# A change to a kernel

A Trainium2 kernel in raw Bass. Each change is traced through the code before it is run; then its result is given, and at the end why.

## The inputs

From the reference program:

~~~python
D_MODEL = 1024
BATCH = 1
SEQ = 512
DEPTH = 1
CHUNK = 64
HEAD_DIM = 64
RWKV_HEADS = 8
D_RWKV = RWKV_HEADS * HEAD_DIM
DECAY_LORA = 64
ICLR_LORA = 64
DECAY_SCALE = 0.606531
GN_EPS = 64e-5
ATT_HEADS = 8
D_ATT = ATT_HEADS * HEAD_DIM
IDX_HEADS = 8
IDX_DIM = 64
TOPK_MAX = 256
Q_BLOCK = 128
NORM_EPS = 1e-6
N_RWKV_COLS = 3 * D_RWKV + DECAY_LORA + ICLR_LORA + D_RWKV
N_DSA_COLS = 3 * D_ATT + D_ATT + IDX_HEADS * IDX_DIM + IDX_DIM + IDX_HEADS
N_MERGE_COLS = 2 * D_MODEL
N_IN = N_RWKV_COLS + N_DSA_COLS + N_MERGE_COLS
RWKV_SPLITS = (D_RWKV, 2 * D_RWKV, 3 * D_RWKV, 3 * D_RWKV + DECAY_LORA,
               3 * D_RWKV + DECAY_LORA + ICLR_LORA)
DSA_SPLITS = (D_ATT, 2 * D_ATT, 3 * D_ATT, 4 * D_ATT,
              4 * D_ATT + IDX_HEADS * IDX_DIM,
              4 * D_ATT + IDX_HEADS * IDX_DIM + IDX_DIM)
_first_inputs = first_inputs
_narrow_inputs = first_inputs
GRID_W = 64
CTX_LEN = 256
D_MIX = D_MODEL
CONV_CH = D_MIX // 2
CONV_WIDTH = 31
def setup_inputs(seed=0):
    out = dict(first_inputs(seed))
    for name, value in second_inputs(seed + 1).items():
        if name != "x":
            out[name + "_2"] = value
    for name, value in third_inputs(seed + 2).items():
        if name != "x":
            out[name + "_3"] = value
    return out
def setup_inputs(seed=0):
    import zlib
    import numpy as np
    out = dict(_drawn_inputs(seed))
    spreads = {}
    factors = {'q_gain': 5.89,
     'k_gain': 7.6,
     'b_mod_2': 2.92,
     'norm_mix_g_2': 8.0,
     'conv_b_2': 7.84,
     'conv_ln_g_2': 8.0,
     'conv_ln_b_2': 8.0,
     'rpb_2': 8.0,
     'norm_ffn_g_2': 6.184}
    for name, (base, spread) in spreads.items():
        noise = np.random.default_rng([zlib.crc32(name.encode()), seed]).standard_normal(out[name].shape)
        drawn = base * np.exp(spread * noise) if base else spread * noise
        out[name] = jnp.asarray(drawn.astype(out[name].dtype))
    for name, factor in factors.items():
        out[name] = (out[name] * factor).astype(out[name].dtype)
    return out
~~~

## The kernel

This version passes the check below. Parts that the changes do not touch are left out, as marked.

~~~python
from contextlib import ExitStack
import numpy as np
import concourse.bass as bass
from concourse import mybir
F32 = mybir.dt.float32
ALU = mybir.AluOpType
ACT = mybir.ActivationFunctionType
AXX = mybir.AxisListType.X
MUL, ADD, SUB, MAX, MIN = ALU.mult, ALU.add, ALU.subtract, ALU.max, ALU.min
P = 128
T = 512
D = 1024
KD = D // P
TB = T // P
L = 256
HD = 64
BIG = 1e30
BANKS = 8
RING = 4
# ... lines 20 to 26 left out
        self.sem, self.total, self.base = sem, 0, 0
# ... lines 28 to 30 left out
    def at(self, n):
        return self.base + n
class Line:
    def __init__(self, eng, own):
        self.eng, self.own = eng, own
    def __call__(self, ins, sig=None, step=1):
        sig = sig or self.own
        ins.then_inc(sig.sem, step)
        sig.total += step
        self.eng.wait_ge(sig.sem, sig.total)
    def after(self, sig, n):
        self.eng.wait_ge(sig.sem, sig.at(n))
# ... lines 43 to 56 left out
MASKS = ["ident", "ones", "blk64", "mU16", "mL16", "mUoff", "mU", "mUI", "mLI", "bd", "adm", "iota", "win"]
def mask_arrays():
# ... lines 59 to 61 left out
    m = {
        "ident": row == col, "ones": np.ones((P, P), bool), "blk64": c64,
        "mU16": (row < col) & c16, "mL16": (row > col) & c16, "mUoff": (row < col) & c64 & ~c16,
        "mU": (row < col) & c64, "mUI": (row <= col) & c64, "mLI": (row >= col) & c64, "bd": c64,
        "iota": (col % 64 + 1) * np.ones((P, 1)),
# ... lines 67 to 70 left out
class Chip:
    def __init__(self, nc, ctx, arrays, plan):
        self.nc, self.ctx, self.A, self.plan = nc, ctx, arrays, plan
        def sb(name, shape, dt=F32):
            return ctx.enter_context(nc.sbuf_tensor(name, shape, dt))
        self.xT = sb("xT", [P, KD, T])
        self.hT = sb("hT", [P, KD, T])
        self.ring = sb("weight_ring", [P, RING, SLOT])
        self.W = sb("work", [P, 12, 2048])
        self.vec = sb("vectors", [P, NVEC])
        self.msk = sb("masks", [P, len(MASKS) * P])
        self.csil = sb("silu_of_conditions", [P, KD, 32])
        self.mstage = sb("modulation_rows", [P, 4, P])
        self.mod1 = sb("mod1", [P, 24])
        self.mod2 = sb("mod2", [P, 48, 2])
        self.sm = sb("small", [P, 192])
        self.eps = sb("eps", [P, 4])
# ... lines 88 to 94 stand in the diff
        self.loaded = [self.counter(f"weights_loaded{i}") for i in range(len(self.slots))]
        first = len(block1_plan(arrays) + block2_mixer_plan(arrays))
        self.slot_of = [(i - first) % len(self.slots) if first <= i < first + 12 * E_ else i % RING
                        for i in range(len(plan))]
        self.arrived = {}
        self.issued = 0
        self.used = 0
    def counter(self, name):
        if name not in self.S:
            self.S[name] = Counter(self.ctx.enter_context(self.nc.semaphore(name)))
        return self.S[name].rebase()
    def counters(self, *names):
        return [self.counter(n) for n in names]
    def v(self, name, i=0, n=None):
        a, w = AT[name]
        return self.vec[:, a + i:a + i + (n or 1)]
    def m(self, name):
        i = MASKS.index(name)
        return self.msk[:, i * P:(i + 1) * P]
    def m4(self, name):
        return self.m(name).unsqueeze(1).to_broadcast([P, 4, P])
    def slot(self, i, n=1, kt=None):
        a = self.W[:, i:i + n, :].rearrange("p s n -> p (s n)")
        return a.rearrange("p (k t) -> p k t", t=T)
# ... lines 119 to 123 left out
    def stream(self, sp, upto):
        upto = min(upto, len(self.plan))
        while self.issued < upto:
            i = self.issued
            if self.plan[i] is None:
                self.issued += 1
                continue
            sources, kt, c = self.plan[i]
            before = [j for j in range(i) if self.slot_of[j] == self.slot_of[i] and self.plan[j] is not None]
            if before:
                sp.wait_ge(*self.free_at[before[-1]])
            sig = self.loaded[self.slot_of[i]]
            dst = self.block_view(i)
            for src, c0, n in sources:
                sp.dma_start(dst[:, :, c0:c0 + n], src).then_inc(sig.sem, 16)
                sig.total += 16
            self.arrived[i] = (sig.sem, sig.total)
            self.issued += 1
    def block_view(self, i):
        _, kt, c = self.plan[i]
        return self.slots[self.slot_of[i]][:, 0:kt * c].rearrange("p (k c) -> p k c", k=kt)
    def block_wait(self, eng, i):
        eng.wait_ge(*self.arrived[i])
def blocks(w, c0, c1):
    kt = w.shape[0] // P
    width = min(SLOT // kt, 512)
    out = []
    for c in range(c0, c1, width):
        n = min(width, c1 - c)
        out.append(([(w[:, c:c + n].rearrange("(k p) c -> p k c", p=P), 0, n)], kt, n))
    return out
# ... lines 155 to 162 left out
def project(ch, nblocks, tiles, ahead=RING, extra_sync=None, vector_after=None, scalar_after=None,
            banks=BANKS, tensor_beside={}, vector_beside={}, scalar_beside={}, norm=None):
    nc = ch.nc
    first = ch.used
    R = banks
    ready, by_act, by_dve = ch.counters("tile_ready", "tile_scalar_done", "tile_vector_done")
    na = np.cumsum([t[5][0] is not None for t in tiles])
    nv = np.cumsum([t[5][1] is not None for t in tiles])
    def shape(t):
        b, kind, where, src, ntok, _ = t
# ... lines 173 to 180 left out
    for n, t in enumerate(tiles):
        if t[0] is not None:
            ch.free_at[first + t[0]] = (ready.sem, ready.at(n + 1))
    with nc.Block() as block:
        @block.sync
        def _(sp):
            if extra_sync:
                extra_sync(sp)
            ch.stream(sp, first + nblocks + ahead)
        @block.tensor
        def _(pe):
            last = -1
            tensor_beside.get(-1, nothing)(pe)
            for n, t in enumerate(tiles):
                b, kind, where, src, ntok, ev = t
                i = first + b if b is not None else None
                if b is not None and b != last:
                    ch.block_wait(pe, i)
# ... lines 199 to 206 left out
                if kind == "X":
                    pe.wait_ge(by_act.sem, by_act.at(int(na[where])))
                    ins = pe.transpose(bank[:, 0:P], src, ch.m("ident"))
                    ins.then_inc(ready.sem, 1)
# ... lines 211 to 214 left out
                _, kt, c = ch.plan[i]
# ... lines 216 to 233 left out
                ins.then_inc(ready.sem, 1)
# ... lines 235 to 237 left out
        def _(act):
            a = Line(act, ch.S["scalar_step"])
            if norm:
                norm.root(a, act)
                norm.add_shift(a, act)
            scalar_beside.get(-1, nothing)(a, act)
            for n, t in enumerate(tiles):
                if t[5][0] is not None:
                    m, f = shape(t)
                    a.after(ready, n + 1)
                    t[5][0](a, act, ch.ps[0:m, n % R, 0:f], by_act)
                scalar_beside.get(n, nothing)(a, act)
            if scalar_after:
                scalar_after(a, act)
        @block.vector
        def _(dve):
            v = Line(dve, ch.S["vector_step"])
            if norm:
                norm.scale(v, dve)
            vector_beside.get(-1, nothing)(v, dve)
            for n, t in enumerate(tiles):
                if t[5][1] is not None:
                    m, f = shape(t)
                    v.after(ready, n + 1)
                    if t[5][0] is not None:
                        v.after(by_act, int(na[n]))
                    t[5][1](v, dve, ch.ps[0:m, n % R, 0:f], by_dve)
                vector_beside.get(n, nothing)(v, dve)
            if vector_after:
                vector_after(v, dve)
    ch.used = first + nblocks
def weave(main, side):
    out = []
    for i in range(max(len(main), len(side))):
        out += [x[i] for x in (main, side) if i < len(x)]
    return out
def modulated(ch, tiles, nblocks, bands):
# ... lines 275 to 278 left out
    def turn_rows(i, m):
        dst, bias, first = bands[i]
# ... lines 281 to 304 left out
def inverse_root(a, act, out, src, scale, eps, done):
    a(act.activation(out, src, ACT.Ln, bias=eps, scale=scale))
    a(act.activation(out, out, ACT.Exp, scale=-0.5), done)
class Norm:
    def __init__(self, ch, src, dst, ntok, gain, shift, bank, sq, room, tag=""):
        self.ch, self.src, self.dst, self.n, self.gain, self.bias = ch, src, dst, ntok, gain, shift
        self.kt, self.bank = src.shape[1], ch.ps[:, bank, 0:ntok]
        self.sq, self.rstd, self.tmp = sq[:, :, 0:ntok], room[:, 0, 0:ntok], room[:, 1:3, 0:ntok]
        self.squares, self.sums, self.rooted, self.scaled, self.shifted = ch.counters(
            *[tag + n for n in ("norm_squares", "norm_sums", "norm_root", "norm_scaled", "norm_shifted")])
    def square(self, k):
        def part(a, act):
            if k >= 4:
                a.after(self.sums, k - 3)
            a(act.square(self.sq[:, k % 4, :], self.src[:, k, :]), self.squares)
        return part
    def sum(self, k):
        def part(pe):
            pe.wait_ge(self.squares.sem, self.squares.at(k + 1))
            pe.matmul(self.bank, self.ch.m("ones"), self.sq[:, k % 4, :], start=k == 0,
                      stop=k == self.kt - 1).then_inc(self.sums.sem, 1)
            self.sums.total += 1
        return part
# ... lines 328 to 345 left out
def finish_norm(ch, norm, then=None):
    with ch.nc.Block() as block:
        @block.scalar
        def _(act):
            a = Line(act, ch.S["scalar_step"])
            norm.root(a, act)
            norm.add_shift(a, act)
            for k in range(norm.kt if then else 0):
                norm.wait(act, k)
                then.square(k)(a, act)
        @block.vector
        def _(dve):
            norm.scale(Line(dve, ch.S["vector_step"]), dve)
        @block.tensor
        def _(pe):
            for k in range(norm.kt if then else 0):
                then.sum(k)(pe)
def seq(*parts):
    def run(*engine):
        for part in parts:
            part(*engine)
    return run
class Beside:
    def __init__(self):
        self.tensor, self.scalar, self.vector = {}, {}, {}
    def add(self, where, tensor=None, scalar=None, vector=None):
        place = int(np.floor(where))
        for parts, key, part in ((self.tensor, where, tensor), (self.scalar, place, scalar),
                                 (self.vector, place, vector)):
            if part:
                parts[key] = seq(parts[key], part) if key in parts else part
    def project(self, ch, nblocks, tiles, **options):
        project(ch, nblocks, tiles, tensor_beside=self.tensor, scalar_beside=self.scalar,
                vector_beside=self.vector, **options)
def beside_stream(norm, n0=0):
    vector_done = norm.ch.S["tile_vector_done"]
    def square(k):
        def part(a, act):
            a.after(vector_done, n0 + k + 1)
            norm.square(k)(a, act)
        return part
    kt = norm.kt
    scalar = {n0 + k: square(k) for k in range(kt)}
# ... lines 389 to 435 stand in the diff
    for b, (dst, first) in enumerate(outs):
        for j in range(1 if first == 12 else 4):
            t4 = tmp[:, len(tiles) % 4, :]
            one_mu, mu = ch.sm[:, 32 + first + j:33 + first + j], ch.v("mu", first + j)
            def part_a(a, act, ps, sig, t4=t4, one_mu=one_mu):
                a(act.activation(t4, ps, ACT.Identity, scale=one_mu, bias=ch.eps[:, 2:3]), sig)
            def part_v(v, dve, ps, sig, t4=t4, mu=mu, o=dst[:, j, :]):
                v(dve.tensor_copy(o[:, 0:1], t4[:, 0:1]))
                v(dve.scalar_tensor_tensor(o[:, 1:T], ps[:, 0:T - 1], mu, t4[:, 1:T], MUL, ADD), sig)
            tiles.append((b, "T", j * P, ch.hT, T, (part_a, part_v)))
    woven, n = modulated(ch, tiles, 5, bands2(ch, 0, 5))
# ... lines 447 to 453 stand in the diff
    th, keep, wup = (ch.slot(11)[:, i, :] for i in (1, 2, 3))
    kk, kka, key = ch.slot(4), ch.slot(6), ch.slot(7)
    before, cum, inverse = ch.slot(8), ch.slot(5), ch.slot(10)
    aux = ch.counter("aux_loaded")
    (sq_ready, th_ready, products, lora_out, roots, cum_ready, exps, cml_ready, bonus_in) = ch.counters(
        "key_square_ready", "tanh_ready", "prep_products", "lora_read", "roots_ready", "cum_ready",
        "exps_ready", "cml_ready", "bonus_in_ready")
    by_dve = ch.S["tile_vector_done"]
    def load(sp):
        for dst, src in ((wup[0:64, :], ch.A["w_up"]), (wup[64:128, :], ch.A["a_up"])):
            sp.dma_start(dst, src).then_inc(aux.sem, 16)
            aux.total += 16
    def product(pe, *args):
        pe.matmul(*args, start=True, stop=True).then_inc(products.sem, 1)
        products.total += 1
# ... lines 469 to 550 left out
def rwkv_transpose(ch):
    nc, ps = ch.nc, ch.ps
    pairs = [(ch.slot(6), ch.slot(9)), (ch.slot(7), ch.slot(10)), (ch.slot(2), ch.slot(11)),
             (ch.slot(4), ch.rslot(7))]
    turned, copied = ch.counters("turned", "turned_copied")
    with nc.Block() as block:
        @block.tensor
        def _(pe):
            for n in range(16):
                src = pairs[n // 4][0]
                if n >= 4:
                    pe.wait_ge(copied.sem, copied.at(n - 3))
                for j in range(4):
                    ins = pe.transpose(ps[:, n % 4, j * P:(j + 1) * P], src[:, j, (n % 4) * P:(n % 4 + 1) * P],
                                       ch.m("ident"))
                ins.then_inc(turned.sem, 1)
                turned.total += 1
        @block.scalar
        def _(act):
            a = Line(act, ch.S["scalar_step"])
            for n in range(16):
                a.after(turned, n + 1)
                a(act.copy(pairs[n // 4][1][:, n % 4, :], ps[:, n % 4, :]), copied)
def rwkv_within_chunks(ch):
    nc, ps = ch.nc, ch.ps
# ... lines 576 to 588 left out
    def steps(half):
        def gram(left, right):
            def f(b, s):
                h, rows, j = head(half, b)
# ... lines 593 to 596 left out
        def value(left):
            def f(b, s):
                h, _, _ = head(half, b)
# ... lines 600 to 613 left out
    with nc.Block() as block:
        @block.tensor
        def _(pe):
            n = 0
            for half in range(2):
                for left_right, how, _ in steps(half):
                    for b in range(4):
                        if n >= 4:
                            pe.wait_ge(evacuated.sem, evacuated.at(n - 3))
                        h, rows, j = head(half, b)
# ... lines 624 to 641 left out
        def _(dve):
            v = Line(dve, ch.S["vector_step"])
            n = 0
            for half in range(2):
                for left_right, how, out in steps(half):
                    for b in range(4):
                        h, rows, j = head(half, b)
# ... lines 649 to 669 left out
def rwkv_chain(ch):
    nc, ps = ch.nc, ch.ps
# ... lines 672 to 679 left out
    def read_state(c):
        def part(pe):
            s, rows = c // 2, slice(64 * (c % 2), 64 * (c % 2) + 64)
# ... lines 683 to 689 left out
    def write_state(c):
        def part(pe):
            s, rows = c // 2, slice(64 * (c % 2), 64 * (c % 2) + 64)
# ... lines 693 to 702 left out
    def update(v, dve):
        v(dve.memset(states[0], 0.0), s_ready)
        for c in range(8):
            s, rows = c // 2, slice(64 * (c % 2), 64 * (c % 2) + 64)
# ... lines 707 to 715 left out
    beside = Beside()
# ... lines 717 to 722 left out
    tiles = [(0, "N", s * P, ch.hT, T, copy_to(v_keys[:, s, :])) for s in range(4)]
    beside.project(ch, 1, tiles, banks=2, ahead=1)
def rwkv_output(ch):
    nc, ps = ch.nc, ch.ps
# ... lines 727 to 731 left out
    cen, sq = ch.slot(0), [ch.rpiece(9 + i) for i in range(4)]
    q, k = ch.slot(9), ch.slot(10)
    grams, masked, y_sum, y_out, sums, cen_out, sq_out, roots = ch.counters(
        "grams", "grams_masked", "y_sum", "y_out", "y_means", "y_centred", "y_squares", "y_roots")
    B0 = 2
    def pair_grams(j):
        def part(pe):
            for e in range(2):
                rows = slice(64 * e, 64 * e + 64)
# ... lines 741 to 753 left out
    def pair_output(j):
        def part(pe):
# ... lines 756 to 762 left out
            for e in range(2):
                rows, hc = slice(64 * e, 64 * e + 64), slice((2 * j + e) * HD, (2 * j + e + 1) * HD)
# ... lines 765 to 773 left out
    def mean(j):
        def part(pe):
            pe.wait_ge(y_out.sem, y_out.at(j + 1))
            pe.wait_ge(masked.sem, masked.at(16))
            pe.matmul(ps[:, B0 + j, :], ch.m("blk64"), yT[:, j, :], start=True, stop=True).then_inc(sums.sem, 1)
            sums.total += 1
        return part
    def square_mean(j):
        def part(pe):
            pe.wait_ge(sq_out.sem, sq_out.at(j + 1))
            pe.matmul(ps[:, B0 + j, :], ch.m("blk64"), sq[j], start=True, stop=True).then_inc(sums.sem, 1)
# ... lines 785 to 811 left out
    def square(a, act):
        for j in range(4):
            a.after(cen_out, j + 1)
            a(act.square(sq[j], cen[:, j, :]), sq_out)
# ... lines 816 to 820 left out
    beside = Beside()
# ... lines 822 to 829 left out
    tiles = [(3 * b, "T", j * P, ch.hT, T, copy_to(dst[:, j, :])) for b, dst in ((0, q), (1, k)) for j in range(4)]
    beside.project(ch, 4, tiles, banks=2, ahead=1)
def head_norm(ch, beside, places, tiles, mask, width, bank, sq, rt, eps_col=0):
    ps = ch.ps
    squares, sums, roots, normed = ch.counters("hn_squares", "hn_sums", "hn_roots", "hn_normed")
    def square(i):
        def part(a, act):
            if i >= 4:
                a.after(sums, i - 3)
            a(act.square(sq[:, i % 4, :], tiles[i][0]), squares)
        return part
    def total(i):
        def part(pe):
            pe.wait_ge(squares.sem, squares.at(i + 1))
            if i >= 2:
                pe.wait_ge(roots.sem, roots.at(i - 1))
            pe.matmul(ps[:, bank + i % 2, :], ch.m(mask), sq[:, i % 4, :], start=True, stop=True).then_inc(sums.sem, 1)
# ... lines 847 to 868 left out
class Attention:
    def __init__(self, ch, units, scale, bank, width, room, sinks=False):
        self.ch, self.units, self.scale, self.sinks = ch, units, scale, sinks
# ... lines 872 to 876 left out
        self.S = [wide[:, i * 768:(i + 1) * 768] for i in range(3)]
# ... lines 878 to 906 left out
    def tensor(self, i):
        def part(pe):
# ... lines 909 to 911 left out
            if 2 <= i < self.N + 2:
# ... lines 913 to 919 left out
                ins.then_inc(self.turned.sem, 1)
# ... lines 921 to 992 left out
    def spread(self, beside, places, first=0):
# ... lines 994 to 1000 left out
    tiles = [(0, "T", j * P, ch.hT, T, act_to(gate[:, j, :], ACT.Silu)) for j in range(4)]
    tiles += [(1, "T", j * P, ch.hT, T, copy_to(iq[:, j, :])) for j in range(4)]
    tiles += [(2, "T", 0, ch.hT, T, copy_to(ik[:, 0, :]))]
# ... lines 1004 to 1006 left out
    tiles, n = modulated(ch, tiles, 3, bands2(ch, 5, 10))
    beside = Beside()
# ... lines 1009 to 1011 left out
    beside.project(ch, n, tiles, banks=6)
def dsa_scores(ch):
    nc, ps = ch.nc, ch.ps
# ... lines 1015 to 1019 left out
    with nc.Block() as block:
        @block.tensor
        def _(pe):
            for i, (s, h) in enumerate(units):
                if i >= 4:
                    pe.wait_ge(relus.sem, relus.at(i - 3))
                rows, n = slice(64 * (h % 2), 64 * (h % 2) + 64), P * (s + 1)
                pe.matmul(ps[:, i % 4, 0:n], iq[rows, h // 2, s * P:(s + 1) * P], ik[rows, 0, 0:n],
                          start=True, stop=True).then_inc(dots.sem, 1)
                dots.total += 1
        @block.scalar
        def _(act):
            a = Line(act, ch.S["scalar_step"])
            for i, (s, h) in enumerate(units):
                a.after(dots, i + 1)
                if i >= 4:
                    a.after(added, i - 3)
                n = P * (s + 1)
                a(act.activation(rel[:, i % 4, 0:n], ps[:, i % 4, 0:n], ACT.Relu, scale=HD ** -0.5), relus)
        @block.vector
        def _(dve):
            v = Line(dve, ch.S["vector_step"])
            for i, (s, h) in enumerate(units):
                v.after(relus, i + 1)
                n = P * (s + 1)
                w = iw[:, 8 * s + h:8 * s + h + 1]
                if h == 0:
                    v(dve.tensor_scalar(score[:, s, 0:n], rel[:, i % 4, 0:n], w, None, MUL), added)
                else:
                    v(dve.scalar_tensor_tensor(score[:, s, 0:n], rel[:, i % 4, 0:n], w, score[:, s, 0:n], MUL, ADD),
                      added)
def dsa_select(ch):
    score, bias = ch.slot(8), ch.slot(7)
    best = ch.sm[:, 152:160]
    def run(v, dve):
        v(dve.tensor_copy(bias[:, 0, 0:P], ch.m("adm")))
        for s in range(1, 4):
            n = P * (s + 1)
            row = score[:, s, 0:n]
            v(dve.tensor_tensor(row[:, n - P:n], row[:, n - P:n], ch.m("adm"), ADD))
            for _ in range(P // 8):
# ... lines 1061 to 1064 left out
def dsa_attention(ch, tiles):
    q, k, v, gate, bias, out = (ch.slot(9), ch.slot(10), ch.slot(4), ch.slot(3), ch.slot(7), ch.slot(11))
    units = []
    for h in range(8):
        rows, j = slice(64 * (h % 2), 64 * (h % 2) + 64), h // 2
        for s in range(4):
            n = P * (s + 1)
            def close(line, dve, ps, sig, j=j):
                line(dve.tensor_tensor(out[:, j, :], ps, gate[:, j, :], MUL), sig)
            units.append(dict(
                q=q[rows, j, s * P:(s + 1) * P], keys=[(k[rows, j, 0:n], 0)],
                biases=[(bias[:, s, 0:n], 0, n)], plain=[], cols=n,
                values=[v[:, t, h * HD:(h + 1) * HD] for t in range(s + 1)],
                rows=rows, col=s * P, close=close if h % 2 == 1 and s == 3 else None))
    beside = Beside()
    att = Attention(ch, units, HD ** -0.5, bank=3, width=1, room=ch.slot(0, 2))
    att.spread(beside, [-1] * 3 + sorted(halves(0, 8) * 2))
# ... lines 1082 to 1090 stand in the diff
    rwkv_output(ch)
    dsa_projection(ch)
    dsa_scores(ch)
    ga = ch.slot(5, 2)
    project(ch, 2, [(b, "T", j * P, ch.hT, T, act_to(ga[:, 4 * b + j, :], ACT.Sigmoid)) for b in range(2)
                    for j in range(4)], vector_after=dsa_select(ch))
    merged, gb, y, yb, tmp = ga, ch.slot(0, 2), ch.slot(2), ch.slot(11), ch.slot(9)
    tiles = []
    for b in range(2):
        for j in range(4):
            def part(v, dve, ps, sig, n=4 * b + j):
                v(dve.tensor_tensor(merged[:, n, :], ps, ga[:, n, :], MUL), sig)
            tiles.append((b, "T", j * P, y, T, (None, part)))
    dsa_attention(ch, tiles)
    tiles = [(b, "T", j * P, ch.hT, T, act_to(gb[:, 4 * b + j, :], ACT.Sigmoid)) for b in range(2) for j in range(4)]
    for b in range(2):
        for j in range(4):
            def part(v, dve, ps, sig, n=4 * b + j):
# ... lines 1109 to 1115 stand in the diff
    for b in range(2):
        for j in range(4):
            def part(v, dve, ps, sig, n=4 * b + j):
                v(dve.scalar_tensor_tensor(ch.xT[:, n, :], ps, ch.mod1[:, 16 + n:17 + n], ch.xT[:, n, :], MUL, ADD), sig)
            tiles.append((b, "T", j * P, merged, T, (None, part)))
    ctxT, hcT = (ch.W[:, i, :].rearrange("p (k t) -> p k t", t=L) for i in (2, 11))
    norm = Norm(ch, ch.xT, ch.hT, T, [ch.sm[:, 24 + i:25 + i] for i in range(8)],
                [ch.mod2[:, i, 0:1] for i in range(8)], 7, ch.slot(0), ch.slot(10))
    context = Norm(ch, ctxT, hcT, L, [ch.sm[:, 32 + i:33 + i] for i in range(8)],
                   [ch.mod2[:, i, 1:2] for i in range(8)], 6, ch.slot(3), ch.slot(4), "context_")
    aux = ch.counter("aux_loaded")
    tensor, scalar = beside_stream(norm)
    def load(sp):
        sp.dma_start(ctxT, ch.A["ctxT"].rearrange("(k p) t -> p k t", p=P)).then_inc(aux.sem, 16)
        aux.total += 16
    def context_squares(a, act):
        a.after(aux, 16)
        seq(*[context.square(k) for k in range(8)])(a, act)
    tensor[2] = seq(tensor[2], *[context.sum(k) for k in range(8)])
    scalar[1] = seq(scalar[1], context_squares)
    scalar[2] = seq(scalar[2], context.root, context.add_shift)
    project(ch, 2, tiles, banks=6, extra_sync=load, tensor_beside=tensor, scalar_beside=scalar,
            vector_beside={2: context.scale})
# ... lines 1139 to 1151 stand in the diff
        @block.vector
        def _(dve):
            v = Line(dve, ch.S["vector_step"])
            for o, j, c, g in ((24, 8, 0, "norm_mix_g_2"), (32, 8, 1, "norm_mix_g_2"), (40, 32, 0, "norm_ffn_g_2")):
                v(dve.scalar_tensor_tensor(ch.sm[:, o:o + 8], ch.mod2[:, j:j + 8, c], 1.0, ch.v(g, 0, 8), ADD, MUL))
def conv_taps(ch, vpad, y):
    def run(v, dve):
        for j in range(4):
            for w in range(31):
                src, tap = vpad[:, j, w:w + T], ch.v("conv_w_2", 4 * w + j)
                if w == 0:
                    v(dve.tensor_scalar(y[:, j, :], src, tap, ch.v("conv_b_2", j), MUL, ADD))
                else:
                    v(dve.scalar_tensor_tensor(y[:, j, :], src, tap, y[:, j, :], MUL, ADD))
    return run
def conv_norm(ch, y, sq, room, bank):
    ps = ch.ps
    mean, rstd = room[:, 0, :], room[:, 1, :]
    sums, centred, squares, root, made = ch.counters("cn_sums", "cn_centred", "cn_squares", "cn_root", "cn_made")
    def total(pe):
        for j in range(4):
            ins = pe.matmul(ps[:, bank, :], ch.m("ones"), y[:, j, :], start=j == 0, stop=j == 3)
        ins.then_inc(sums.sem, 1)
        sums.total += 1
    def square_total(pe):
        for j in range(4):
            pe.wait_ge(squares.sem, squares.at(j + 1))
            ins = pe.matmul(ps[:, bank, :], ch.m("ones"), sq[:, j, :], start=j == 0, stop=j == 3)
        ins.then_inc(sums.sem, 1)
        sums.total += 1
    def centre(v, dve):
        v.after(sums, 1)
# ... lines 1184 to 1190 left out
    def square(a, act):
        for j in range(4):
            a.after(centred, j + 1)
            a(act.square(sq[:, j, :], y[:, j, :]), squares)
# ... lines 1195 to 1203 left out
def neighbourhood_attention(ch, y):
# ... lines 1205 to 1210 left out
    def load(sp):
        softened = att.softened
        for h in range(8):
            if h >= 2:
                sp.wait_ge(softened.sem, softened.at(4 * (h - 1)))
            sp.dma_start(tab[h % 2], ch.A["rpb"][:, h * 896:(h + 1) * 896]).then_inc(loaded.sem, 16)
            loaded.total += 16
            sp.wait_ge(loaded.sem, loaded.total)
    units = []
    for h in range(8):
        rows, j = slice(64 * (h % 2), 64 * (h % 2) + 64), h // 2
# ... lines 1222 to 1225 left out
        for s in range(4):
            def close(line, dve, ps, sig, j=j):
                line(dve.tensor_copy(out[:, j, :], ps), sig)
            units.append(dict(
# ... lines 1230 to 1232 left out
                rows=rows, col=s * P, close=close if h % 2 == 1 and s == 3 else None,
                prepare=prepare if s == 0 else None))
    att = Attention(ch, units, HD ** -0.5, bank=0, width=2, room=ch.slot(9, 2))
    (total, square_total), (square, take_root, finish), (centre, scale), made = conv_norm(
        ch, y, ch.slot(5), ch.slot(6), 7)
# ... lines 1238 to 1241 left out
    beside = Beside()
# ... lines 1243 to 1245 left out
    beside.project(ch, 0, [], extra_sync=load)
def block2_mixer(ch, norm):
# ... lines 1248 to 1254 left out
    tiles = [(0, "T", j * P, ch.hT, T, copy_to(a_[:, j, :])) for j in range(4)]
    with nc.Block() as block:
        @block.vector
        def _(dve):
            Line(dve, ch.S["vector_step"])(dve.memset(vpad, 0.0))
    for j in range(4):
        def part_a(a, act, ps, sig, j=j):
            a(act.activation(sig_g[:, j, :], ps, ACT.Sigmoid), sig)
        def part_v(v_, dve, ps, sig, j=j):
            v_(dve.tensor_tensor(vpad[:, j, 15:15 + T], a_[:, j, :], sig_g[:, j, :], MUL), sig)
        tiles.append((1, "T", j * P, ch.hT, T, (part_a, part_v)))
    tiles += [(2, "T", j * P, ch.hT, T, copy_to(q[:, j, :])) for j in range(4)]
    tiles += [(3, "T", j * P, ch.hT, T, copy_to(k[:, j, 0:T])) for j in range(4)]
    tiles += [(3, "T", j * P, hcT, L, copy_to(k[:, j, T:T + L])) for j in range(4)]
    tiles += [(4, "N", s * P, ch.hT, T, copy_to(v[:, s, :])) for s in range(4)]
    tiles += [(4, "N", s * P, hcT, L, copy_to(v[:, 4 + s, :])) for s in range(2)]
    project(ch, 5, tiles, vector_after=conv_taps(ch, vpad, y), norm=norm)
    neighbourhood_attention(ch, y)
    tiles = []
# ... lines 1274 to 1277 left out
            tiles.append((b, "T", j * P, ch.slot(7, 2), T, (None, part)))
    norm = Norm(ch, ch.xT, ch.hT, T, [ch.sm[:, 40 + i:41 + i] for i in range(8)],
                [ch.mod2[:, 24 + i, 0:1] for i in range(8)], 7, ch.slot(0), ch.slot(1))
    tensor, scalar = beside_stream(norm)
    project(ch, 2, tiles, banks=7, tensor_beside=tensor, scalar_beside=scalar)
    return norm
def route(ch):
    nc, ps = ch.nc, ch.ps
# ... lines 1286 to 1291 left out
    aux, turned, copied, steps, expd, aff_turned = ch.counters(
        "aux_loaded", "route_turned", "route_copied", "route_steps", "route_exp", "affinities_turned")
    with nc.Block() as block:
        @block.sync
        def _(sp):
            sp.dma_start(wr, ch.A["w_router_2"].rearrange("(k p) e -> p k e", p=P)).then_inc(aux.sem, 16)
            aux.total += 16
            ch.stream(sp, ch.used + RING + 2)
            sp.wait_ge(turned.sem, turned.at(9))
            ch.stream(sp, ch.used + RING + 3)
        @block.tensor
        def _(pe):
# ... lines 1304 to 1308 left out
            ins.then_inc(turned.sem, 1)
            for n in range(8):
# ... lines 1311 to 1320 left out
                ins.then_inc(turned.sem, 1)
# ... lines 1322 to 1324 left out
            ins.then_inc(turned.sem, 1)
# ... lines 1326 to 1328 left out
        def _(act):
            a = Line(act, ch.S["scalar_step"])
            a.after(expd, 1)
            a(act.activation(aff, aff, ACT.Exp), expd)
            for n in range(8):
                a.after(turned, n + 2)
                a(act.copy(hN[:, n // 2, (n % 2) * 512:(n % 2 + 1) * 512], ps[:, 1 + n % 4, :]), copied)
        @block.vector
        def _(dve):
# ... lines 1338 to 1357 left out
def experts(ch):
    nc, ps = ch.nc, ch.ps
# ... lines 1360 to 1370 left out
    first = ch.used
    norm = Norm(ch, ch.xT, ch.xT, T, [ch.v("norm_final_g_2", i) for i in range(8)], None, 0, ch.slot(0), ch.slot(9))
# ... lines 1373 to 1377 left out
    for e in range(E_):
        for i in range(8):
            ch.free_at[first + 12 * e + i] = (gate_up.sem, gate_up.at(4 * e + i // 2 + 1))
        for i in range(4):
            ch.free_at[first + 12 * e + 8 + i] = (down.sem, down.at(4 * e + i + 1))
    with nc.Block() as block:
        @block.sync
        def _(sp):
            ch.stream(sp, first + 12 * E_ + RING)
        @block.tensor
        def _(pe):
# ... lines 1389 to 1407 left out
            def gate_and_up(e, n):
                b0 = first + 12 * e + 2 * n
                w = [ch.block_view(b0 + q) for q in range(2)]
                ch.block_wait(pe, b0)
                ch.block_wait(pe, b0 + 1)
# ... lines 1413 to 1420 left out
            def scatter(e):
                pe.wait_ge(y_ready.sem, y_ready.at(e + 1))
                for n in range(8):
# ... lines 1424 to 1428 left out
                    rows = slice(64 * q, 64 * q + 64)
# ... lines 1430 to 1433 left out
            for e in range(E_):
# ... lines 1435 to 1446 left out
                ins.then_inc(turned.sem, 1)
# ... lines 1448 to 1453 left out
                ins.then_inc(turned.sem, 1)
# ... lines 1455 to 1457 left out
                for i in range(4):
                    w = ch.block_view(first + 12 * e + 8 + i)
                    ch.block_wait(pe, first + 12 * e + 8 + i)
# ... lines 1461 to 1473 left out
        def _(act):
# ... lines 1475 to 1497 left out
        def _(dve):
# ... lines 1499 to 1530 left out
    ch.used = first + 12 * E_
    return norm
def block2(ch, norm):
    norm = block2_mixer(ch, norm)
    finish_norm(ch, norm)
    route(ch)
    norm = experts(ch)
# ... lines 1538 to 1552 left out
def even_gating(ch, beside, n0):
    ps = ch.ps
# ... lines 1555 to 1563 left out
    def load(sp):
        sp.dma_start(c[:, 0:3 * D], ch.A["gmlp"]).then_inc(loaded.sem, 16)
# ... lines 1566 to 1610 left out
def window_attention(ch):
# ... lines 1612 to 1617 left out
    def load(sp):
        sp.dma_start(band[:, 0:768], ch.A["band"]).then_inc(loaded.sem, 16)
# ... lines 1620 to 1639 left out
    tiles = [(b, "T", j * P, ch.hT, T, act_to(gate[:, 4 * b + j, :], ACT.Silu)) for b in range(2) for j in range(4)]
    tiles += [(2 + t[0],) + t[1:] for t in share_tiles(ch, ch.slot(0, 2), 4, 2)]
    beside = Beside()
    att = Attention(ch, units, P ** -0.5, bank=3, width=1, room=ch.slot(4, 2), sinks=True)
    att.spread(beside, halves(0, 2) + [2, 2.5, 3] + sorted(halves(4, 16) + [4, 6, 8, 10, 12]))
    beside.project(ch, 4, tiles, banks=3, extra_sync=load)
def share_tiles(ch, source, per, nblocks):
    tiles = []
# ... lines 1648 to 1651 left out
            tiles.append((b, "T", j * P, source, T, (None, part)))
# ... lines 1653 to 1655 left out
    project(ch, nblocks, share_tiles(ch, source, per, nblocks), banks=7, tensor_beside=tensor, scalar_beside=scalar)
# ... lines 1657 to 1660 left out
    tiles = []
    for b in range(2):
        tiles += [(b, "T", j * P, ch.hT, T, copy_to(u[:, 4 * b + j, :])) for j in range(4)]
# ... lines 1664 to 1666 left out
        tiles += [(4 + b, "T", j * P, ch.hT, T, act_to(z[:, 4 * b + j, :], ACT.Silu)) for j in range(4)]
    project(ch, 6, tiles, norm=norm)
    q, kv = ch.slot(9, 2), ch.slot(11)
    vb = kv[:, 2:4, :].rearrange("p a t -> p (a t)").rearrange("p (s c) -> p s c", c=256)
    tiles = []
    for b in range(2):
        tiles += [(b, "T", j * P, ch.hT, T, copy_to(q[:, 4 * b + j, :])) for j in range(4)]
    tiles += [(2, "T", j * P, ch.hT, T, copy_to(kv[:, j, :])) for j in range(2)]
    tiles += [(2, ("N", 256, 512), s * P, ch.hT, T, copy_to(vb[:, s, :])) for s in range(4)]
    beside = Beside()
    load = even_gating(ch, beside, 4)
    beside.project(ch, 3, tiles, banks=4, extra_sync=load)
# ... lines 1679 to 1684 left out
        def _(dve):
            v = Line(dve, ch.S["vector_step"])
            for i, n in enumerate(("hgrn_gamma_fwd_3", "hgrn_gamma_bwd_3")):
                v(dve.tensor_tensor(ch.sm[:, 16 * i:16 * i + 16], ch.v(n, 16, 16), ch.v(n, 0, 16), SUB))
    with ch.nc.Block() as block:
        @block.scalar
        def _(act):
            a = Line(act, ch.S["scalar_step"])
            a(act.activation(ch.sm[:, 32:64], ch.sm[:, 0:32], ACT.Sigmoid, scale=-1.0))
            a(act.activation(ch.sm[:, 0:32], ch.sm[:, 0:32], ACT.Sigmoid))
def odd_group(ch, G, norm):
    ps = ch.ps
    F, B, I, Z = [ch.slot(i) for i in (1, 2, 3, 4)]
# ... lines 1698 to 1706 left out
    by_dve, by_act = ch.S["tile_vector_done"], ch.S["tile_scalar_done"]
    logged, scanned, decayed, ended = ch.counters("f_logged", "decay_scanned", "decay_exponents", "end_keys_ready")
    turned, natural, kv, stepped, grams, masked, summed, squared, sums, rooted, done = ch.counters(
        "end_keys_turned", "end_keys_natural", "kv_products", "states_stepped", "odd_grams", "odd_masked",
        "odd_summed", "odd_squared", "odd_sums", "odd_rooted", "odd_heads_done")
    tiles = share_tiles(ch, Z, 8, 1) if G else []
# ... lines 1713 to 1715 left out
    for d, dst in ((0, F), (1, B)):
# ... lines 1717 to 1724 left out
            tiles.append((b0 + d, "T", j * P, ch.hT, T, (part_a, part_v)))
# ... lines 1726 to 1728 left out
        def q_a(a, act, ps, sig, j=j, tmp=tmp):
# ... lines 1730 to 1732 left out
        def q_v(v, dve, ps, sig, j=j, tmp=tmp):
            for d in range(2):
                v(dve.tensor_tensor(qd[d][:, j, :], qd[d][:, j, :], tmp, MUL), sig if d else None)
        tiles.append((b0 + 3, "T", j * P, ch.hT, T, (q_a, q_v)))
    tiles += [(b0 + 4, "T", j * P, ch.hT, T, act_to(Z[:, j, :], ACT.Silu)) for j in range(4)]
    def turn(d):
        def part(pe):
# ... lines 1740 to 1746 left out
            ins.then_inc(turned.sem, 1)
# ... lines 1748 to 1797 left out
    def norm_sum(h):
        def part(pe):
            pe.wait_ge(squared.sem, squared.at(h + 1))
            if 1 <= h < 3:
                pe.wait_ge(rooted.sem, rooted.at(h))
            pe.matmul(ps[:, sum_bank(h), :], ch.m("ones"), qd[0][:, h, :], start=True, stop=True).then_inc(sums.sem, 1)
# ... lines 1804 to 1824 left out
    def square(h):
        def part(a, act):
            a.after(summed, h + 1)
            a(act.square(qd[0][:, h, :], ps[:, 3 + h % 2, :]), squared)
        return part
# ... lines 1830 to 1915 left out
    norm = even_layer(ch, norm)
# ... lines 1917 to 1929 left out
        ch = Chip(nc, ctx, A, plan(A))
        norm = block1(ch)
        norm = block2(ch, norm)
# ... lines 1933 to 1936 left out
def write_out(ch, norm, out):
    done = ch.counter("output_written")
    rows = out.rearrange("(k p) t -> p k t", p=P)
    with ch.nc.Block() as block:
        @block.scalar
        def _(act):
            norm.root(Line(act, ch.S["scalar_step"]), act)
        @block.vector
        def _(dve):
            norm.scale(Line(dve, ch.S["vector_step"]), dve)
        @block.sync
        def _(sp):
            for k in range(0, KD, 2):
                norm.wait(sp, k + 1)
                sp.dma_start(rows[:, k:k + 2, :], ch.xT[:, k:k + 2, :]).then_inc(done.sem, 16)
            sp.wait_ge(done.sem, 16 * (KD // 2))
# ... lines 1953 to 1997 left out
~~~

## The check

Each version is built for the chip and then run in the instruction-level simulator with its race detector on. The run must end, and the outputs must be finite and agree with the reference within bounds. A version can fail by a data race, a semaphore race, a deadlock, NaN or inf, wrong values, a read of memory that it has not written, or a refusal by the build. The simulator fills memory that was never written with NaN and refuses most reads of bytes that still belong to an earlier tile.

## Change 1, to the kernel above

~~~diff
--- before.py
+++ after.py
@@ -88,7 +88,7 @@
         self.ps = ctx.enter_context(nc.psum_tensor("ps", [P, BANKS, 512], F32))
         self.S = {}
         self.free_at = {}
-        for n in ("tensor_step", "vector_step", "scalar_step", "pool_step", "aux_loaded"):
+        for n in ("tensor_step", "vector_step", "scalar_step", "pool_step", "aux_loaded", "tile_vector_done"):
             self.counter(n)
         more = [self.slot(10, 2), self.slot(8, 2), self.hT[:, :, :]]
         self.slots = [self.ring[:, i, :] for i in range(RING)] + [a.rearrange("p k t -> p (k t)") for a in more]
@@ -389,47 +389,90 @@
     tensor = {n0 + k + 1: norm.sum(k) for k in range(kt - 1)}
     tensor[n0 + kt - 1] = seq(norm.sum(kt - 2), norm.sum(kt - 1))
     return tensor, scalar
-def load_constants(ch):
-    nc, A = ch.nc, ch.A
-    got = ch.counter("aux_loaded")
+ADA_ORDER = [0, 1024, 512, 1536]
+def block1_start(ch):
+    nc, A, ps = ch.nc, ch.A, ch.ps
+    got_vec, got_x, got_masks = ch.counters("vectors_loaded", "x_loaded", "masks_loaded")
+    zeroed, conditions, squares, sums, rooted, rows, staged, turned, ready = ch.counters(
+        "conditions_zeroed", "conditions_ready", "norm_squares", "norm_sums", "norm_root", "ada_rows", "ada_staged",
+        "ada_turned", "h_ready")
+    sq, rstd = ch.slot(4, 2), ch.slot(6)[:, 0, :]
+    for b in range(4):
+        ch.free_at[b] = (rows.sem, rows.at(b + 1))
     with nc.Block() as block:
         @block.sync
         def _(sp):
-            for dst, src in ((ch.vec[:, :], A["vectors"]), (ch.msk[:, :], A["masks"]),
-                             (ch.xT[:, :, :], A["xT"].rearrange("(k p) t -> p k t", p=P))):
+            for dst, src, got in ((ch.vec[:, :], A["vectors"], got_vec),
+                                  (ch.xT[:, :, :], A["xT"].rearrange("(k p) t -> p k t", p=P), got_x),
+                                  (ch.msk[:, :], A["masks"], got_masks)):
                 sp.dma_start(dst, src).then_inc(got.sem, 16)
                 got.total += 16
-            ch.stream(sp, RING)
-            sp.wait_ge(got.sem, got.total)
+            ch.stream(sp, RING + RING)
+        @block.tensor
+        def _(pe):
+            pe.wait_ge(got_masks.sem, got_masks.at(16))
+            for k in range(KD):
+                pe.wait_ge(squares.sem, squares.at(k + 1))
+                ins = pe.matmul(ps[:, 7, :], ch.m("ones"), sq[:, k, :], start=k == 0, stop=k == KD - 1)
+            ins.then_inc(sums.sem, 1)
+            sums.total += 1
+            pe.wait_ge(conditions.sem, conditions.at(3))
+            for b in range(4):
+                w = ch.block_view(b)
+                ch.block_wait(pe, b)
+                for k in range(KD):
+                    for g in range(4):
+                        ins = pe.matmul(ps[32 * g:32 * g + 32, b, 0:P], ch.csil[:, k, :], w[:, k, g * P:(g + 1) * P],
+                                        start=k == 0, stop=k == KD - 1)
+                ins.then_inc(rows.sem, 1)
+                rows.total += 1
+                pe.wait_ge(staged.sem, staged.at(b + 1))
+                pe.transpose(ps[:, (4, 5, 6, 0)[b], 0:P], ch.mstage[:, b, :], ch.m("ident")).then_inc(turned.sem, 1)
+                turned.total += 1
+        @block.scalar
+        def _(act):
+            a = Line(act, ch.S["scalar_step"])
+            act.wait_ge(got_vec.sem, got_vec.at(16))
+            a.after(zeroed, 1)
+            for i, name in enumerate(("c", "c_2", "c_ctx_2")):
+                a(act.activation(ch.csil[:, :, i], ch.v(name, 0, 8), ACT.Silu), conditions)
+            act.wait_ge(got_x.sem, got_x.at(16))
+            for k in range(KD):
+                a(act.square(sq[:, k, :], ch.xT[:, k, :]), squares)
+            a.after(sums, 1)
+            inverse_root(a, act, rstd, ps[:, 7, :], 1.0 / D, ch.eps[:, 0:1], rooted)
+            for b in range(4):
+                a.after(rows, b + 1)
+                a(act.copy(ch.mstage[:, b, :], ps[:, b, 0:P]), staged)
         @block.vector
         def _(dve):
             v = Line(dve, ch.S["vector_step"])
+            v(dve.memset(ch.csil[:, :, :], 0.0))
             for i, e in enumerate((1e-6, 64e-5, 0.0, 1.0)):
-                v(dve.memset(ch.eps[:, i:i + 1], e))
-            v(dve.memset(ch.csil[:, :, :], 0.0))
-    with nc.Block() as block:
-        @block.scalar
-        def _(act):
-            a = Line(act, ch.S["scalar_step"])
-            for i, name in enumerate(("c", "c_2", "c_ctx_2")):
-                a(act.activation(ch.csil[:, :, i], ch.v(name, 0, 8), ACT.Silu))
-def block1_modulation(ch):
-    bands = [(ch.mod1[:, 4 * b:4 * b + 4].unsqueeze(2), ch.v("b_ada", 4 * b, 4), 0) for b in range(6)]
-    tiles, n = modulated(ch, [], 0, bands)
-    norm = Norm(ch, ch.xT, ch.hT, T, [ch.sm[:, 24 + k:25 + k] for k in range(8)],
-                [ch.mod1[:, k:k + 1] for k in range(8)], 7, ch.slot(4), ch.slot(5))
-    project(ch, n, tiles, banks=7, tensor_beside={0: seq(*[norm.sum(k) for k in range(8)])},
-            scalar_beside={0: seq(*[norm.square(k) for k in range(8)])})
-    with ch.nc.Block() as block:
-        @block.vector
-        def _(dve):
-            v = Line(dve, ch.S["vector_step"])
-            v(dve.scalar_tensor_tensor(ch.sm[:, 24:32], ch.mod1[:, 8:16], 1.0, ch.v("norm_w", 0, 8), ADD, MUL))
+                v(dve.memset(ch.eps[:, i:i + 1], e), zeroed if i == 3 else None)
+            dve.wait_ge(got_vec.sem, got_vec.at(16))
             v(dve.tensor_scalar(ch.sm[:, 32:49], ch.v("mu", 0, 17), -1.0, 1.0, MUL, ADD))
-    return norm
+            v.after(rooted, 1)
+            for k in range(KD):
+                v(dve.tensor_tensor(ch.hT[:, k, :], ch.xT[:, k, :], rstd, MUL))
+            for b, first in enumerate(ADA_ORDER):
+                v.after(turned, b + 1)
+                j = first // P
+                v(dve.tensor_tensor(ch.mod1[:, j:j + 4], ps[:, (4, 5, 6, 0)[b], 0:P].rearrange("p (g r) -> p g r", r=32)[:, :, 0],
+                                    ch.v("b_ada", j, 4), ADD))
+                if first >= 1024:
+                    i = j - 8
+                    v(dve.scalar_tensor_tensor(ch.sm[:, 24 + i:28 + i], ch.mod1[:, j:j + 4], 1.0, ch.v("norm_w", i, 4),
+                                               ADD, MUL))
+                    for k in range(i, i + 4):
+                        v(dve.tensor_scalar(ch.hT[:, k, :], ch.hT[:, k, :], ch.sm[:, 24 + k:25 + k], ch.mod1[:, k:k + 1],
+                                            MUL, ADD), ready)
+    ch.used = 4
+def gate_bands(ch):
+    return [(ch.mod1[:, 4 * b:4 * b + 4].unsqueeze(2), ch.v("b_ada", 4 * b, 4), 0) for b in range(4, 6)]
 def bands2(ch, b0, b1):
     return [(ch.mod2[:, 4 * b:4 * b + 4, :], ch.v("b_mod_2", 4 * b, 4), 1) for b in range(b0, b1)]
-def block1_rwkv_projection(ch, norm):
+def block1_rwkv_projection(ch):
     tmp = ch.slot(9)
     outs = [(ch.slot(11), 12), (ch.slot(1), 4), (ch.slot(0), 0), (ch.slot(2), 8), (ch.slot(3), 13)]
     tiles = []
@@ -447,7 +490,7 @@
     at = [next(i for i, w in enumerate(woven) if w[5] is t[5]) for t in tiles]
     beside = Beside()
     load = rwkv_prepare(ch, beside, at[1:5], at[5:9], at[13:17])
-    beside.project(ch, n, woven, banks=4, ahead=0, norm=norm, extra_sync=load)
+    beside.project(ch, n, woven, banks=4, ahead=0, extra_sync=load)
 def rwkv_prepare(ch, beside, k_at, r_at, g_at):
     ps = ch.ps
     rT, kT, vT, lora = ch.slot(0), ch.slot(1), ch.slot(2), ch.slot(11)[:, 0, :]
@@ -1082,9 +1125,8 @@
     beside.project(ch, 2, tiles, banks=3)
 def block1(ch):
     A = ch.A
-    load_constants(ch)
-    norm = block1_modulation(ch)
-    block1_rwkv_projection(ch, norm)
+    block1_start(ch)
+    block1_rwkv_projection(ch)
     rwkv_transpose(ch)
     rwkv_within_chunks(ch)
     rwkv_chain(ch)
@@ -1109,7 +1151,7 @@
                 v(dve.tensor_tensor(tmp[:, n % 4, :], ps, gb[:, n, :], MUL), sig)
                 v(dve.tensor_tensor(merged[:, n, :], merged[:, n, :], tmp[:, n % 4, :], ADD))
             tiles.append((2 + b, "T", j * P, yb, T, (None, part)))
-    tiles, n = modulated(ch, tiles, 4, bands2(ch, 10, 12))
+    tiles, n = modulated(ch, tiles, 4, gate_bands(ch) + bands2(ch, 10, 12))
     project(ch, n, tiles)
     block2_gains(ch)
     tiles = []
@@ -1139,13 +1181,14 @@
     return norm
 def block1_plan(A):
     w, m = A["w_in"], blocks(A["w_mod_2"], 0, 6144)
-    return (blocks(A["w_ada"], 0, 3072)
+    ada = [blocks(A["w_ada"], c, c + 512)[0] for c in ADA_ORDER + [2048, 2560]]
+    return (ada[0:4]
             + weave(blocks(w, 1536, 1664) + blocks(w, 512, 1024) + blocks(w, 0, 512) + blocks(w, 1024, 1536)
                     + blocks(w, 1664, 2176), m[0:5])
             + blocks(w, 3200, 3712) + blocks(w, 2176, 2688) + [None, None] + blocks(w, 2688, 3200)
             + weave(blocks(w, 3712, 4736) + joined(w, [(4736, 4800), (4736, 4800), (4800, 4808)]), m[5:10])
             + blocks(w, 4808, 5832) + blocks(A["w_a_out"], 0, 1024)
-            + weave(blocks(w, 5832, 6856) + blocks(A["w_b_out"], 0, 1024), m[10:12])
+            + weave(blocks(w, 5832, 6856) + blocks(A["w_b_out"], 0, 1024), ada[4:6] + m[10:12])
             + blocks(A["w_o"], 0, 1024))
 def block2_gains(ch):
     with ch.nc.Block() as block:
~~~

### Trace

1. Hunks in order.
 - Init: "tile_vector_done" is created early.
 - `load_constants` and `block1_modulation` become `block1_start`. It touches vec, xT, msk, csil, eps, W slots 4 to 6, mstage, mod1, sm 24:49, hT, PSUM banks 0 to 7, ring blocks 0 to 7 and nine new counters. `gate_bands` is new.
 - The projection drops `norm=norm`.
 - `block1` makes the new calls.
 - The w_b_out project now carries gate bands plus bands 10 and 11.
 - `block1_plan` puts four w_ada blocks first and moves two late.

2. Constants. Does each reader have its data? ACT waits `got_vec.at(16)` and `zeroed`. The `zeroed` signal sits on the fourth eps memset, and each earlier memset (csil included) was waited by `Line`. ACT waits `got_x` before squaring. PE waits `got_masks`. DVE waits `got_vec`, and it reads xT only after `rooted`, which follows sums, squares and got_x. Each DMA has its own semaphore, so no partial counts mix.

3. Statistics. PE waits squares 1 to 8, writes bank 7 and increments sums once. ACT then runs Ln and Exp into rstd and increments rooted once, and DVE waits 1. `eps[:, 0:1]` is ordered by zeroed. The names norm_squares, norm_sums and norm_root return later, and their totals were advanced here, so the rebase stays right.

4. Modulation rows. For b=0, 32 matmuls go to bank 0, quadrants 0 to 3, with start at k=0 in each quadrant. The Trainium skill's PSUM page says zero regions are per bank and quadrant, so the four open groups are independent. rows=1, ACT copies to mstage, staged=1, and the transpose goes to bank 4. For b=2 it goes to bank 6. For b=3, does the transpose into bank 0 meet ACT's read of bank 0? PE has waited staged 4, beyond staged 1. DVE reads banks 4, 5, 6 and 0 after turned 1 to 4, while PE writes other banks. No cycle exists: ACT reaches rows after rooted, and PE gave sums before rows.

5. Order of values. ADA_ORDER gives j = 0, 8, 4, 12. At j=8, i=0, and mod1[0:4] is already made. At j=12, i=4, and mod1[4:8] is made. Column `(g r)` with r=0 is condition c of group g. The result is hT = x·rstd·(1+scale)·w + shift, as before. The operands are [P,512] with [P,1] scalars, and a single PSUM input per instruction, which is legal.

6. Streaming at the start. `ch.stream(sp, RING + RING)` issues 0 to 7. Blocks 4 to 7 wait rows 1 to 4 through `free_at`. `ch.used = 4`, and the projection takes 4 to 13 with ahead=0, so issue stops at 14. Arrival values exist, and this closes.

7. The late gates. The main list has 2+2 blocks and the side list 4. The tile side passes nblocks 4 and four bands in the same order. Bands 4 and 5 write mod1[16:24], first read in the following w_o project. The body of `modulated` is left out, but its other calls already use unequal and equal lengths. This holds.

8. The ring positions. `slot_of` is `i % RING` here. What does removing two early blocks do to what follows? Before: 6 w_ada, ten woven at 6 to 15, then 3200 at 16 (slot 0), 2176 at 17 (slot 1), None at 18 and 19 (slots 2 and 3), 2688 at 20 (slot 0). After: ten woven at 4 to 13, 3200 at 14 (slot 2), 2176 at 15 (slot 3), None at 16 and 17 (slots 0 and 1), 2688 at 18 (slot 2).

9. Who depends on the None slots? `stream` skips them, so they leave two ring slots without a load. The ring doubles as scratch: `rwkv_transpose` writes `ch.rslot(7)`, and `rwkv_output` writes `ch.rpiece(9 + i)`. Both definitions are left out. A [P,4,512] half of a 4096-wide slot gives eight halves for four slots, so index 7 reads as the second half of ring slot 3. That fits the old layout, which kept slots 2 and 3 clear.

10. Follow that reading. In the old version `rwkv_chain` (first=16, one block, ahead=1) issued 16 and 17 into slots 0 and 1, and scratch stayed intact. In the new version first=14 and `ch.stream(sp, 14 + 1 + 1)` issues 14 into slot 2 and 15 into slot 3. Block 15 waits only `free_at[11]`, a tile of the first projection, long satisfied. Its DMA therefore starts at once and writes slot 3, where the turned operand lies. Nothing in `stream` waits for scratch readers.

11. Could the scratch be dead by then? The chain's and output's operand lines are left out. The two Nones span the output's four blocks (`3 * b`), which shows that ring scratch is live through rwkv_output. There the new version also loads 18 into slot 2, after block 14 is freed by the chain's tiles. So weight DMAs and scratch accesses share bytes with no ordering, and block 15's weights could also be overwritten by scratch before they are used.

12. Could the index be derived from the plan instead? The printed lines do not show it. The total plan length stays equal (4+2 against 6), so from the late gates on, indices regain their former slots. Only the stretch between is shifted by two.

13. Weighing. The start block closes everywhere; its riskiest access, the bank 0 reuse, closes at `pe.wait_ge(staged.sem, staged.at(b + 1))`. The shifted ring is the one fault. Weight loads are forecast to land in ring slots 2 and 3 while the RWKV stages still use them as scratch, which the race detector would meet first as an unordered DMA write beside engine accesses. Wrong values would follow. The doubt lies in the unseen ring helpers.

Verdict before the run: it fails with a data race (chance of passing: 24 in 100).

### Result

The version failed with a data race.

~~~text
RaceCondition: Single-core race (core 0)
WRITE(weight_ring) without proper synchronization with prior op WRITE(weight_ring) that updates weights_loaded2 to 64, but this WRITE only waited on weights_loaded2 >= 48. The prior op is SDMA packets on HWDGE queue of SP (qSPDynamicHW) engines 0,1,2,3,4,5,6,7,8,9,10,11,12,13,14,15 (#19 on engine 0).
Prior Instruction I-2492 :  SP DMACopy wait:S[tile_ready]>=19 out=[dt.float32@weight_ring_set+8192:[[16384, 128], [512, 8], [1, 512]]] in=[dt.float32@in_w_in_set+3200:[[6856, 128], [877568, 8], [1, 512]]] queue=qSPDynamicHW mode=Copy oob_is_err=True cce_op=AluOpType.bypass single_packet=False ant_dge_precooked=True  update:S[weights_loaded2]+=16
Current Instruction I-2651 : DVE Memset out=[dt.float32@weight_ring_set+8192:[[16384, 128], [1, 512]]] mode=Const constant=0  update:S[state_ready]++1
~~~

## Trying a fix

Step 10 found it. Columns 3200 are block 14, the fourth load of ring slot 2: `weights_loaded2` reaches 64, and offset 8192 is slot 2's start. The unordered access is the chain's `dve.memset(states[0], 0.0)`, which had waited only for block 10's count, 48.

~~~diff
--- before.py
+++ after.py
@@ -408,5 +408,5 @@
                 sp.dma_start(dst, src).then_inc(got.sem, 16)
                 got.total += 16
-            ch.stream(sp, RING + RING)
+            ch.stream(sp, RING + RING + 2)
         @block.tensor
         def _(pe):
@@ -468,5 +468,5 @@
                         v(dve.tensor_scalar(ch.hT[:, k, :], ch.hT[:, k, :], ch.sm[:, 24 + k:25 + k], ch.mod1[:, k:k + 1],
                                             MUL, ADD), ready)
-    ch.used = 4
+    ch.used = 6
 def gate_bands(ch):
     return [(ch.mod1[:, 4 * b:4 * b + 4].unsqueeze(2), ch.v("b_ada", 4 * b, 4), 0) for b in range(4, 6)]
@@ -1153,5 +1153,5 @@
             tiles.append((2 + b, "T", j * P, yb, T, (None, part)))
     tiles, n = modulated(ch, tiles, 4, gate_bands(ch) + bands2(ch, 10, 12))
-    project(ch, n, tiles)
+    project(ch, n + 2, tiles)
     block2_gains(ch)
     tiles = []
@@ -1183,5 +1183,5 @@
     w, m = A["w_in"], blocks(A["w_mod_2"], 0, 6144)
     ada = [blocks(A["w_ada"], c, c + 512)[0] for c in ADA_ORDER + [2048, 2560]]
-    return (ada[0:4]
+    return (ada[0:4] + [None, None]
             + weave(blocks(w, 1536, 1664) + blocks(w, 512, 1024) + blocks(w, 0, 512) + blocks(w, 1024, 1536)
                     + blocks(w, 1664, 2176), m[0:5])
@@ -1189,5 +1189,5 @@
             + weave(blocks(w, 3712, 4736) + joined(w, [(4736, 4800), (4736, 4800), (4800, 4808)]), m[5:10])
             + blocks(w, 4808, 5832) + blocks(A["w_a_out"], 0, 1024)
-            + weave(blocks(w, 5832, 6856) + blocks(A["w_b_out"], 0, 1024), ada[4:6] + m[10:12])
+            + weave(blocks(w, 5832, 6856) + blocks(A["w_b_out"], 0, 1024), ada[4:6] + m[10:12]) + [None, None]
             + blocks(A["w_o"], 0, 1024))
 def block2_gains(ch):
~~~

Two empty entries after the early w_ada blocks put the projection back at 6 to 15 and the chain's loads at 16 and 17, in slots 0 and 1. Two more after the late gates make later indices four higher, so their slots are unchanged. `ch.used` and `n + 2` skip the entries, and streaming to 10 still loads four projection blocks early. The new risk is a miscounted index or a value fault that the race hid; the start itself closes. Chance of passing: 86 in 100.

The patched version passed the check.

The run confirms that emptying slots 2 and 3 again removes the race and that the patched counts and values hold in the simulator; the patched version was not run on a chip. The patch cures the fault and gives up neither the early start nor the late gates. The second `[None, None]` with `n + 2` was not run apart from the rest, so its need is not proven.

## Why change 1 failed

The rule comes from the code and the message: nothing in `stream` waits for the uses of ring scratch, so the scratch is safe only if every load into its slot is ordered before or after those uses. In the kernel before the change, the `[None, None]` entries kept these slots without a load.

A chip would be harmed: live weights and states share bytes, and the Trainium skill's DMA page makes the completion semaphore the ordering a kernel author has.

The trace in hindsight. The shifted ring is the real cause. Step 8 decided it by putting 3200 in slot 2, and step 10 showed that the chain issues it.

Step 10 followed block 15 into slot 3, "where the turned operand lies". That rests on the left-out `rslot`, as the live range in step 11 rests on left-out lines. The reported pair is in slot 2; no run reported a race of block 15.

Step 12 is false in "from the late gates on, indices regain": that stage still starts two early, and only w_o and later blocks regain their indices.

The result settles that ring scratch is live in the chain.

To carry over. When blocks are added to or removed from a streamed weight plan whose slot is the index modulo the ring size, recompute the slot of every later block and of each None placeholder, and compare them with the slots that stages use as scratch.
